# Transformer block: four gated token mixers, output projection, and feed-forward layer

A Trainium2 kernel in Tile, and a series of changes to it. Each change is traced through the code, then its result is given.

`stream` loads weights in chunks of 128 by 1024 and splits each into a rounded F32R part on ScalarE and a remainder on VectorE, so that `group_A` and `group_B` can form near-fp32 products from three F32R products summed in `acc` tiles of PSUM. `group_A` yields features on partitions, and `group_B` yields tokens on partitions for the gates and branch projections. RWKV, a linear recurrence, GLA and block-sparse attention each make a 512-wide output that `merge` projects, gates and adds into four `merged` tiles. The mixers' small matmuls use four `mp` PSUM slots and are interleaved with the weight stream through `extras` and the priority bands of `at`. The scheduler derives all semaphores from tile accesses and hands out the slots of each tag in code order.

## The inputs

The reference program's inputs, by name, type and shape:

~~~text
x: float32 [1, 256, 2048]
rel_bias: float32 [32, 4]
attn_norm: float32 [1, 2048]
ffn_norm: float32 [1, 2048]
w_in: float32 [1, 2048, 14044]
gla_w_gk: float32 [1, 16, 256]
gla_b_gk: float32 [1, 256]
gla_out_norm: float32 [1, 128]
lru_conv_w: float32 [1, 4, 512]
lru_conv_b: float32 [1, 512]
lru_w_a: float32 [1, 4, 128, 128]
lru_b_a: float32 [1, 512]
lru_w_i: float32 [1, 4, 128, 128]
lru_b_i: float32 [1, 512]
lru_lambda: float32 [1, 512]
nsa_cmp_pos: float32 [1, 32, 128]
nsa_cmp_k1: float32 [1, 4096, 128]
nsa_cmp_k2: float32 [1, 128, 128]
nsa_cmp_v1: float32 [1, 4096, 128]
nsa_cmp_v2: float32 [1, 128, 128]
nsa_q_norm: float32 [1, 128]
nsa_k_norm: float32 [1, 128]
rwkv_mu: float32 [1, 1984]
rwkv_w0: float32 [1, 512]
rwkv_w_lora: float32 [1, 96, 512]
rwkv_a0: float32 [1, 512]
rwkv_a_lora: float32 [1, 96, 512]
rwkv_g_lora: float32 [1, 256, 512]
rwkv_k_k: float32 [1, 512]
rwkv_k_a: float32 [1, 512]
rwkv_r_k: float32 [1, 8, 64]
rwkv_ln_w: float32 [1, 512]
rwkv_ln_b: float32 [1, 512]
w_branch: float32 [1, 4, 512, 2048]
w_out: float32 [1, 2048, 2048]
ffn_up: float32 [1, 2048, 11264]
ffn_conv_w: float32 [1, 3, 11264]
ffn_conv_b: float32 [1, 11264]
ffn_down: float32 [1, 5632, 2048]
~~~

## The kernel

This version passes the check below. Parts that the changes do not touch are left out, as marked.

~~~python
import math
from contextlib import contextmanager
import numpy as np
import concourse.bacc as bacc
import concourse.bass as bass
import concourse.tile as tile
from concourse import mybir
from concourse.bass_utils import run_bass_kernel_spmd
F32 = mybir.dt.float32
F32R = mybir.dt.float32r
U8 = mybir.dt.uint8
AF = mybir.ActivationFunctionType
ALU = mybir.AluOpType
MULT, ADD, SUB = ALU.mult, ALU.add, ALU.subtract
S = 256
D = 2048
P = 128
NB = 4
DFF = 5632
NEG = -1.0e30
C1 = -0.5 * math.exp(-0.5)
OFF = {}
# ... lines 23 to 31 left out
IN_TOTAL = _o
OFF["pad"] = (IN_TOTAL, 36)
FEAT_GROUPS = (
# ... lines 35 to 47 left out
WIDE = ("r", "gv", "nv")
FFN_PARTS = ((0, 8), (8, 15), (15, 22))
FEAT_W = {n: sum(OFF[m][1] for m in ms) for n, ms in FEAT_GROUPS}
PRM = {}
# ... lines 52 to 59 left out
NPRM = _o
CST = {}
# ... lines 62 to 68 left out
NCST = _o
def _t5_bucket(n):
    n = np.maximum(n, 0)
    nf = np.maximum(n, 1).astype(np.float32)
    large = 16 + (np.log(nf / np.float32(16)) / np.float32(math.log(128 / 16)) * np.float32(16)).astype(np.int32)
    large = np.minimum(large, 31)
    return np.where(n < 16, n, large)
def _constants():
    c = np.zeros((P, NCST), np.float32)
    def put(name, a, rows=slice(0, P)):
        o, w = CST[name]
        c[rows, o:o + w] = a
# ... lines 81 to 111 left out
    dist = 255 - np.arange(384)
    oh = np.zeros((33, 384), np.float32)
    for b in range(32):
        oh[b] = (_t5_bucket(dist) == b) & (dist >= 0)
    oh[32] = dist < 0
    z0 = np.repeat(np.stack([np.eye(32)[:, :16], np.eye(32)[:, 16:]], 0).reshape(2, 512), 64, 0).astype(np.float32)
    return c, gm.reshape(P, -1), z0, oh, hst.reshape(P, 512).astype(np.float32)
def _chunks(w):
    k, n = w.shape
    b = 1024 // n
    return np.ascontiguousarray(w.reshape(k // (b * P), b, P, n).transpose(0, 2, 1, 3)).reshape(k // (b * P), P, b * n)
def _halves(w):
    return _chunks(np.concatenate([w[:, o:o + 256] for o in range(0, w.shape[1], 256)], 0))
def _wide(w):
    return _chunks(np.concatenate([w[:, o:o + 512] for o in range(0, w.shape[1], 512)], 0))
def _layout(i):
    a = {}
    a["x"] = np.ascontiguousarray(i["x"][0].reshape(2, P, 2, 1024).transpose(0, 2, 1, 3)).reshape(4, P, 1024)
    a["xT"] = np.ascontiguousarray(i["x"][0].T.reshape(16, P, S).transpose(1, 0, 2))
    w_in = i["w_in"][0]
    for name, members in FEAT_GROUPS:
        w = np.concatenate([np.zeros((D, OFF[m][1]), np.float32) if m == "pad" else w_in[:, OFF[m][0]:OFF[m][0] + OFF[m][1]]
                            for m in members], 1)
        a["wf_" + name] = _chunks(w) if name in WIDE else _halves(w)
    mo = OFF["merge"][0]
    a["w_gate"] = _wide(w_in[:, mo:mo + 8192])
    a["w_branch"] = np.concatenate([_wide(i["w_branch"][0][n]) for n in range(4)], 0)
    a["w_out"] = _halves(i["w_out"][0])
    up = i["ffn_up"][0]
    a["w_up"] = _halves(np.concatenate([up[:, h * DFF + t * P:h * DFF + t * P + P] for t in range(44) for h in range(2)], 1))
    dn = i["ffn_down"][0]
    a["w_down"] = np.concatenate([_halves(dn[g0 * 256:g1 * 256]) for g0, g1 in FFN_PARTS], 0)
    prm = np.zeros((P, NPRM), np.float32)
    def put(name, vec):
        o, w = PRM[name]
        prm[:, o:o + w] = np.reshape(vec, (w, P)).T
# ... lines 148 to 197 left out
class Kern:
    def __init__(self, tc, A, pools):
        self.tc, self.nc, self.A = tc, tc.nc, A
        self.pools = pools
        self.nt = 0
    @contextmanager
    def at(self, band):
        tc = self.tc
        old = tc.cur_priority
        tc.cur_priority = self.bands.get(band, BAND[band])
        yield
        self.bands[band] = tc.cur_priority
        tc.cur_priority = old
    def sb(self, tag, shape, dt=F32, name=None):
        self.nt += 1
        return self.pools["m"].tile(list(shape), dt, tag=tag, bufs=BUFS[tag], name=f"{name or tag}_{self.nt}")
    def m4(self, name, a=4):
        t = self.sb("m4", [P, 1024], F32, name)
        return t.rearrange("p (a b) -> p a b", a=a)
    def ft(self, name, a=4):
        t = self.sb("ft", [P, 1024], F32, name)
        return t.rearrange("p (a b) -> p a b", a=a)
    def m2(self, name, a=2):
        t = self.sb("m2", [P, 512], F32, name)
        return t.rearrange("p (a b) -> p a b", a=a)
    def m1(self, name, a=4):
        t = self.sb("m1", [P, 256], F32, name)
        return t.rearrange("p (a b) -> p a b", a=a)
    def ps(self, name="mp"):
        self.nt += 1
        return self.pools["mp"].tile([P, 512], F32, tag="mp", name=f"{name}_{self.nt}")
    def sm(self, shape, name="sm"):
        self.nt += 1
        return self.pools["sm"].tile(list(shape), F32, tag=f"sm{self.nt}", bufs=1, name=f"{name}_{self.nt}")
    def col(self, name, j=0, n=1):
        o = PRM[name][0]
        return self.prm[:, o + j:o + j + n]
    def cst(self, name, rows=slice(0, P)):
        if name in self.plain:
            return self.plain[name]
        o, w = CST[name]
        return self.cstt[rows, o:o + w]
    def act(self, out, in_, func, scale=1.0, bias=0.0, **kw):
        return self.nc.scalar.activation(out, in_, func, bias=bias, scale=scale, **kw)
    def stt(self, out, in0, scalar, in1, op0, op1):
        return self.nc.vector.scalar_tensor_tensor(out, in0, scalar, in1, op0=op0, op1=op1)
    def tt(self, out, a, b, op, eng=None):
        return (eng or self.nc.vector).tensor_tensor(out, a, b, op=op)
    def ts(self, out, a, s1, s2, op0, op1=None, eng=None):
        if op1 is None:
            return (eng or self.nc.vector).tensor_scalar(out, a, s1, None, op0=op0)
        return (eng or self.nc.vector).tensor_scalar(out, a, s1, s2, op0=op0, op1=op1)
    def mm(self, out, lhsT, rhs, start=True, stop=True, **kw):
        return self.nc.tensor.matmul(out, lhsT, rhs, start=start, stop=stop, **kw)
    def stream(self, arr, c0, width, nblk):
        nc = self.nc
        nb, ns = 1024 // width, 512 // width
        for d in range(0, nblk, nb):
            if self.extras and not self.first and d % (self.every * nb) == 0:
                self.extras.pop(0)()
            self.nt += 1
            raw = self.pools["w"].tile([P, 1024], F32, tag="raw", bufs=BUFS["raw"], name=f"raw_{self.nt}")
            src = arr[c0 + d // nb]
            if self.first:
                with self.at("load"):
                    nc.sync.dma_start(raw[:, 0:512], src[:, 0:512])
                    nc.sync.dma_start(self.prm, self.A["prm"])
                self.extras.pop(0)()
                with self.at("load"):
                    nc.sync.dma_start(raw[:, 512:1024], src[:, 512:1024])
                self.first = False
            else:
                with self.at("load"):
                    nc.sync.dma_start(raw, src)
            for b in range(2):
                with self.at("split"):
                    self.nt += 1
                    wh = self.pools["w"].tile([P, 512], F32R, tag="wh", bufs=BUFS["wh"], name=f"wh_{self.nt}")
                    wl = self.pools["w"].tile([P, 512], F32R, tag="wl", bufs=BUFS["wl"], name=f"wl_{self.nt}")
                    rb = raw[:, b * 512:(b + 1) * 512]
                    nc.scalar.copy(wh, rb)
                    nc.vector.tensor_tensor(wl, rb, wh.bitcast(F32), op=SUB)
                for o in range(0, 512, width):
                    yield wh[:, o:o + width], wl[:, o:o + width]
    def acc(self):
        self.nt += 1
        t = self.pools["acc"].tile([P, 1024], F32, tag="acc", bufs=2, name=f"acc_{self.nt}")
        return t.rearrange("p (q h t) -> p q h t", q=2, h=2)
    def group_A(self, blocks, nblk, xk, cols=((0, 128), (128, 128)), tiles=None, one=False):
# ... lines 287 to 290 left out
        with self.at("big"):
            for kk in range(nblk):
                wh, wl = next(blocks)
                x = xk(kk).rearrange("p h (a i) -> p h i a", a=2)
                for q, (o, w) in enumerate(cols):
                    out = tiles[q][0:w].rearrange("p h (i a) -> p h i a", a=2)
                    m = self.mm(out[:, 0] if one else out, wh[:, o:o + w], x[:, 0] if one else x, start=(kk == 0), stop=False,
                                skip_group_check=True)
                    if self.pin:
                        self.tc.keep_in_program_order(m)
                        self.pin = False
                    if one:
                        self.mm(out[:, 0], wh[:, o:o + w], x[:, 1], start=False, stop=False, skip_group_check=True)
                    self.mm(out[:, 0 if one else 1], wl[:, o:o + w], x[:, 0], start=False, stop=(kk == nblk - 1), skip_group_check=True)
        return [t.rearrange("p h (i a) -> p h a i", a=2) for t in tiles] if ps is None else ps.rearrange(
            "p q h (i a) -> p q h a i", a=2)
    def group_B(self, blocks, nblk, xk, width):
        v = self.acc().rearrange("p q h t -> p q (h t)")
        with self.at("big"):
            for kk in range(nblk):
                wh, wl = (t.rearrange("p (a i) -> p i a", a=2) for t in next(blocks))
                x = xk(kk)
                for tt in range(2):
                    ss = slice(tt * P, tt * P + P)
                    for pi, (a, b) in enumerate(((0, wh), (0, wl), (1, wh))):
                        m = self.mm(v[:, tt, 0:width].rearrange("p (i a) -> p i a", a=2), x[:, a, ss], b, start=(kk == 0 and pi == 0),
                                    stop=(kk == nblk - 1 and pi == 2), skip_group_check=True)
                        if self.pin:
                            self.tc.keep_in_program_order(m)
                            self.pin = False
        return v[:, :, 0:width].rearrange("p t (i a) -> p t a i", a=2)
    def by_half(self, t):
        return t.rearrange("p q (a i) -> p q a i", a=2)
    def fold(self, dst, ps, rows=P):
        dst = self.by_half(dst)
        self.nc.scalar.copy(dst, ps[0:rows, :, 0])
        self.tt(dst, dst, ps[0:rows, :, 1], ADD)
    def pair(self, tag, name):
        return self.sb(tag, [P, 2, 2, 256], F32R, name)
    def split(self, tag, src, name):
        hi, lo = (self.sb(tag, list(src.shape), F32R, name) for _ in range(2))
        self.nc.scalar.copy(hi, src)
        self.tt(lo, src, hi.bitcast(F32), SUB)
        return hi, lo
    def mm3(self, out, a, b, start=True, stop=True):
        for i, (x, y) in enumerate(((0, 0), (0, 1), (1, 0))):
            self.mm(out, a[x], b[y], start=(start and i == 0), stop=(stop and i == 2))
    def hilo(self, src, scale=1.0, names="x", tag="hh"):
        res = []
        for g in range(2):
            t, v = self.pair(tag, names), src[:, 2 * g:2 * g + 2, :]
            self.act(t[:, :, 0, :], v, AF.Copy, scale=scale)
            self.stt(t[:, :, 1, :], v, scale, t[:, :, 0, :].bitcast(F32), MULT, SUB)
            res.append(t)
        return res
    def norm_split(self, src, gname, k0, dst):
        for a in range(src.shape[1]):
            gn = self.col(gname, k0 + a)
            self.act(dst[:, a, 0, :], src[:, a, :], AF.Copy, scale=gn)
            self.stt(dst[:, a, 1, :], src[:, a, :], gn, dst[:, a, 0, :].bitcast(F32), MULT, SUB)
    def norm_sum(self, src, acc=None):
        nc = self.nc
        sq = self.sb("th", [P, 4, 256], F32, "sq")
        self.act(sq, src, AF.Square)
        g = nc.gpsimd
        self.tt(sq[:, 0:2, :], sq[:, 0:2, :], sq[:, 2:4, :], ADD, g)
        red = self.m1("red", 1)[:, 0, :]
        self.tt(red, sq[:, 0, :], sq[:, 1, :], ADD, g)
        if acc is not None:
            self.tt(red, red, acc, ADD, g)
        return red
    def norm_tok(self):
# ... lines 363 to 378 left out
        rs = self.pools["c"].tile([P, 256], F32, tag="rs", bufs=1, name=f"rs_{self.nt}")
# ... lines 380 to 382 left out
    def norm_fin(self, red):
        nc = self.nc
        ps = self.ps("ss")
        with self.at("big"):
            self.mm(ps[:, 0:256], self.cst("ones"), red)
        rs = self.pools["c"].tile([P, 256], F32, tag="rs", bufs=1, name=f"rs_{self.nt}")
        rt = self.m1("rt", 1)
        self.act(rt[:, 0, :], ps[:, 0:256], AF.Sqrt, scale=1.0 / D, bias=self.cst("eps6"))
        nc.vector.reciprocal(rs, rt[:, 0, :])
        self.rs = rs
        self.rs4 = rs.unsqueeze(1).broadcast_to([P, 4, 256])
    def scaled(self, t, ps, rows=P):
        self.fold(t, ps, rows)
        self.tt(t, t, self.rs4[0:rows, 0:t.shape[1], :], MULT)
    def feat(self, name, hk):
# ... lines 398 to 401 left out
        if name in ("lg", "gqk", "gg", "nkv", "nq"):
            F = self.ft(name)
        else:
            with self.at("evac"):
                F = self.sb("th", [P, 4, 256], F32, "F")
# ... lines 407 to 414 left out
        for h in range(2):
            if name == "misc" and h == 0:
                ps = self.group_A(blocks, 16, hk, cols=((0, 124), (124, 96)))
                with self.at("evac"):
                    for q, rows in ((0, 124), (1, 96)):
                        self.scaled(F[0:rows, q:q + 1, :], ps[:, q:q + 1], rows)
            else:
                ps = self.group_A(blocks, 16, hk)
                with self.at("evac"):
                    self.scaled(F[:, 2 * h:2 * h + 2, :], ps)
            self.tick()
        return F
    def setup(self):
        nc, A = self.nc, self.A
        self.bands = {}
        self.extras = []
        self.first = True
        self.loras = []
        self.pin = False
        c = self.pools["c"]
        with self.at("load"):
            wz = self.sb("pk", [P, 256], F32, "wz")
            nc.vector.memset(wz, 0.0)
            ps = self.ps("wz")
            for n in range(5):
                self.mm(ps[:, 0:256], wz[:, 0:128], wz, start=(n == 0), stop=(n == 4))
        with self.at("load"):
            self.prm = c.tile([P, NPRM], F32, name="prm")
        xg, hl = [], []
        def piece(i):
# ... lines 445 to 449 left out
            with self.at("load"):
                for n in ((0, 1), (1, 2)) if i == 0 else ((0, 2),):
                    nc.sync.dma_start(xg[g][:, 2 * h + n[0]:2 * h + n[1], :], A["xT"][:, 2 * i + n[0]:2 * i + n[1], :])
            with self.at("split"):
                self.norm_split(xg[g][:, sl, :], "attn_g", 2 * i, hl[i])
        self.extras = [lambda i=i: piece(i) for i in range(8)]
        self.every = 1
        self.hl = hl
        ones, eps = c.tile([P, P], F32, name="ones"), c.tile([P, 1], F32, name="eps")
# ... lines 459 to 461 left out
        def consts():
            self.cstt = c.tile([P, NCST], F32, name="cstt")
            self.load_after(self.hl[7][0:1, 1, 1, 0:1], self.cstt, A["cst"])
        def tokens():
            self.xtok = []
            for n in range(4):
                t = self.sb("m4", [P, 1024], F32, "xtok")
                with self.at("load"):
                    self.tc.keep_in_program_order(nc.sync.dma_start(t, A["x"][n]))
                self.xtok.append(t)
        self.consts, self.tokens = consts, tokens
    def shift_evac(self, dst, ps, mu0, n, rows=P):
        for j in range(n):
            m, om = self.col("mu", mu0 + j), self.omu[:, mu0 + j:mu0 + j + 1]
            self.act(dst[0:rows, j, :], ps[0:rows, j, :], AF.Identity, scale=om[0:rows])
            self.stt(dst[0:rows, j, 1:], ps[0:rows, j, :255], m[0:rows], dst[0:rows, j, 1:], MULT, ADD)
# ... lines 478 to 500 left out
    def load_after(self, dep, dst, src):
        d = dst[0:1]
        while len(d.shape) > 2:
            d = d[:, 0]
        with self.at("load"):
            self.nc.gpsimd.tensor_copy(d[:, 0:1], dep)
            self.nc.sync.dma_start(dst, src)
    def lora_load(self, name, dep):
        t = self.sb("mg", [P, 2, 512], F32, name)
        self.load_after(dep[0:1, 0, 0:1], t, self.A[name].rearrange("p (a n) -> p a n", a=2))
        self.loras.append(t)
    def masks_load(self, dep):
        c, nc = self.pools["c"], self.nc
        self.gm = c.tile([P, 6, 64], U8, name="gm")
        self.hst = c.tile([P, 4, P], F32R, name="hst")
        gmf = self.m2("gmf", 8)[:, 0:6, :]
        hs = self.m2("hstf", 4)
        self.load_after(dep[0:1, 0, 0:1], gmf, self.A["gmask"].rearrange("p (l t) -> p l t", l=6))
        self.load_after(dep[0:1, 0, 0:1], hs, self.A["hst"].rearrange("p (j t) -> p j t", j=4))
        with self.at("mix"):
            nc.gpsimd.tensor_copy(self.gm, gmf)
            nc.vector.tensor_copy(self.hst, hs)
# ... lines 523 to 593 left out
        def pre(out, ps):
            self.ts(out, ps, 1e-24, None, ALU.max)
            self.act(out, out, AF.Sqrt)
        def post(jp, pb):
            self.tt(kk[:, 2 * jp:2 * jp + 2, :], kk[:, 2 * jp:2 * jp + 2, :], pb, MULT)
# ... lines 599 to 616 left out
    def rwkv_ops(self, c):
# ... lines 618 to 620 left out
        T = {}
# ... lines 622 to 632 left out
    def flat(self, t):
        return t.rearrange("p j s -> p (j s)")
    def rwkv_blocks(self, Ts):
        nc = self.nc
        H = (slice(0, 64), slice(64, 128))
        n = self.m4("N", 16)
        nd = self.pools["d"].tile([16, P, 64], F32, name="n_rows")
        zd = self.pools["d"].tile([2, 2, 16, 2, 32, 16], F32, name="z_rows")
# ... lines 641 to 657 left out
        for k in range(31):
            r, w = 31 - k, min(k + 1, 16)
            t = tmp[:, 0:r * w].rearrange("p (r w) -> p r w", r=r)
            self.tt(t, nb[:, k + 1:, k:k + 1].broadcast_to([P, r, w]), zb[:, k:k + 1, 0:w].broadcast_to([P, r, w]), MULT)
            self.tt(zb[:, k + 1:, 0:w], zb[:, k + 1:, 0:w], t, ADD)
        y = self.m4("Zb", 16)
# ... lines 664 to 671 left out
    def rwkv_corners(self):
        nc = self.nc
        n, y = self.rw_n, self.rw_zb
        z = self.m4("Z", 16)
        self.tc.keep_in_program_order(nc.vector.transpose(self.flat(z), self.flat(y)))
        ps1 = self.ps("P").rearrange("p (u s) -> p u s", u=16)
        pp = self.m2("pp", 16)
        lo, hi = slice(0, 32), slice(32, 64)
        for u in range(16):
            for o in (0, 64):
                self.mm(ps1[o:o + 32, u, :], n[o + 32:o + 64, u, lo], z[o + 32:o + 64, u, hi], tile_position=(o + 32, o))
        ps2 = self.ps("ZP").rearrange("p (u s) -> p u s", u=16)
        for o, eng in ((0, nc.scalar.copy), (64, nc.vector.tensor_copy)):
            r = slice(o, o + 32)
            eng(pp[r], ps1[r])
            for u in range(16):
                self.mm(ps2[r, u, :], y[r, u, lo], pp[r, u, :], tile_position=(o, o))
            eng(z[r, :, hi], ps2[r])
        self.rw_z = z
    def rwkv_pre(self, c, T):
        nc = self.nc
        ar, bk = T["ar"], T["bk"]
        cs = slice(c * 64, c * 64 + 64)
        H = (slice(0, 64), slice(64, 128))
        mt = self.sb("m4", [P, 2, 4, 128], F32, "mt")
        mask = self.cst("mM").unsqueeze(1).broadcast_to([P, 4, 128])
        pm = [self.ps("M") for _ in range(2)]
        for j in range(4):
            for par in range(2):
                h = H[par]
                m = self.mm(pm[par][:, j * 128:(j + 1) * 128], bk[h, j, par:par + 2, :].rearrange("p a b -> p (a b)"),
                            ar[h, j, :, :].rearrange("p a b -> p (a b)"))
                if j or par:
                    self.tc.keep_in_program_order(m)
        for par in range(2):
            self.tt(mt[:, par], pm[par].rearrange("p (j t) -> p j t", j=4), mask, MULT)
        T["mt"] = mt
        T["z"], T["mt"] = self.rw_z[:, 4 * c:4 * c + 4, :], mt
        uv = self.sb("m2", [P, 4, 2, 64], F32, "uv")
        nc.gpsimd.memset(uv[0:64, :, 0, :], 0.0)
        nc.gpsimd.memset(uv[64:128, :, 1, :], 0.0)
        idn = self.cst("ident")
        for par in range(2):
            for f in range(2):
# ... lines 716 to 720 left out
        if c < 3:
            ec = self.rw_ec[:, :, c:c + 1]
            ht = self.sb("m4", [P, 4, 3, 64], F32, "ht")
            self.tt(ht[:, :, 0:2, :].rearrange("p j a s -> p j (a s)"), bk[:, :, 0:2, :].rearrange("p j a s -> p j (a s)"),
                    ec.broadcast_to([P, 4, 128]), MULT)
            nc.scalar.copy(ht[64:128, :, 2, :], ht[64:128, :, 0, :])
            tk = self.sb("m2", [P, 2, 4, 64], F32, "tk")
            pt = [self.ps("TK")[:, 0:256].rearrange("p (j d) -> p j d", j=4) for _ in range(2)]
            for j in range(4):
                for par in range(2):
                    h = H[par]
                    m = nc.tensor.transpose(pt[par][:, j, :], ht[h, j, par:par + 2, :].rearrange("p a b -> p (a b)"), idn[h, h])
                    if j or par:
                        self.tc.keep_in_program_order(m)
            for par in range(2):
                nc.scalar.copy(tk[:, par], pt[par])
            T["tk"] = tk
        return T
    def rwkv_chain(self, c, T, st):
        nc = self.nc
        H = (slice(0, 64), slice(64, 128))
        ar, mt, z, uv = T["ar"], T["mt"], T["z"], T["uv"]
        g4 = lambda n: self.ps(n)[:, 0:256].rearrange("p (j s) -> p j s", j=4)
        heads = [(j, par, H[par]) for j in range(4) for par in range(2)]
        ps = g4("G")
        for j, par, h in heads:
            self.mm(ps[h, j, :], mt[:, par, j, 0:64], uv[:, j, par, :], start=(j == 0), stop=(st is None), skip_group_check=True)
        if st is not None:
            for j, par, h in heads:
                self.mm(ps[h, j, :], ar[h, j, 0, :], st[h, j, :], start=False, stop=True, skip_group_check=True)
        g = self.m1("G")
        nc.scalar.copy(g, ps)
        ps = g4("U")
        for j in range(4):
# ... lines 755 to 786 left out
        def head_sums(name, pair):
            ps = self.ps(name)
            for q in range(2):
                for i in range(2):
                    self.mm(ps[:, q * 256:(q + 1) * 256], bd, pair[:, q, i, :], start=(i == 0), stop=(i == 1))
            return ps.rearrange("p (q t) -> p q t", q=2)
# ... lines 793 to 798 left out
        def pre(out, ps):
            self.act(out, ps, AF.Sqrt, scale=1.0 / 64, bias=self.cst("epsln"))
        def post(jp, pb):
            for q in range(2):
                j = 2 * jp + q
                self.stt(yc[:, j, :], yc[:, j, :], self.col("ln_w", j), pb[:, q, :], MULT, MULT)
# ... lines 805 to 815 left out
    def rwkv_head(self):
        self.rwkv_kk()
        self.rw_ec = self.sm([P, 4, 4], "ec")
        self.nc.vector.tensor_copy(self.rw_ec, self.ein[:, :, 63:256:64])
        self.rw_T = [self.rwkv_ops(c) for c in range(4)]
        self.rwkv_blocks(self.rw_T)
    def rwkv(self):
        Ts = self.rw_T
        self.rw_y = self.m4("rw_y")
        self.rwkv_pre(0, Ts[0])
        st = None
        for c in range(4):
            if c < 3:
                self.rwkv_pre(c + 1, Ts[c + 1])
            st = self.rwkv_chain(c, Ts[c], st)
        return self.rwkv_post()
    def gelu2(self, out, x, tmp):
        self.act(tmp, x, AF.Square)
        self.ts(tmp, tmp, 0.044715, 1.0, MULT, ADD)
        self.tt(tmp, tmp, x, MULT)
        self.act(tmp, tmp, AF.Tanh, scale=math.sqrt(2.0 / math.pi))
        self.stt(out, tmp, 1.0, x, ADD, MULT)
    def lru_in(self, name, ps):
        if name == "lx":
            xc = self.ft("xc")
            for j in range(4):
                self.act(xc[:, j, :], ps[:, j, :], AF.Identity, scale=self.col("conv_w", 12 + j), bias=self.col("conv_b", j))
                for k in (2, 1, 0):
                    d = 3 - k
                    self.stt(xc[:, j, d:], ps[:, j, :S - d], self.col("conv_w", 4 * k + j), xc[:, j, d:], MULT, ADD)
            self.lr_xc = xc
        else:
            self.lr_g = ps
# ... lines 849 to 937 left out
    def pinned(self, fn):
        mm = self.mm
        def one(*a, **kw):
            return self.tc.keep_in_program_order(mm(*a, **kw))
        self.mm = one
        res = fn()
        self.mm = mm
        self.pin = True
        return res
    def gla(self):
        nc = self.nc
        H = (slice(0, 64), slice(64, 128))
# ... lines 950 to 955 left out
        def scores(Q, K):
            out = [self.ps("gs")[:, 0:256].rearrange("p (a t) -> p a t", a=4) for _ in range(2)]
            for j in range(2):
                for tl in range(2):
                    for odd in range(2):
                        for par in range(2):
                            o = odd ^ par
                            sl = slice(tl * 128 + 64 * o, tl * 128 + 64 * o + 64)
                            self.mm(out[par][H[o], 2 * j + tl, :], K[H[par], j, sl], Q[H[par], j, sl])
            return out
        def operands(lv):
            m = 1 << lv
            bv = b.rearrange("p j (n m) -> p (j n) m", m=2 * m)
            e = self.m2("ge")
            ev = e.rearrange("p j (n m) -> p (j n) m", m=2 * m)
            self.tt(ev, bv, bv[:, :, m - 1:m].broadcast_to([P, 256 // m, 2 * m]), SUB)
            self.act(e, e, AF.Abs)
            self.act(e, e, AF.Exp, scale=-1.0 / 16)
            qe = self.m4("qe")
            self.tt(qe.rearrange("p (a j) t -> p a j t", a=2), qk.rearrange("p (a j) t -> p a j t", a=2),
                    e.unsqueeze(1).broadcast_to([P, 2, 2, 256]), MULT)
            return qe
        qes = [operands(0)]
        ps = self.pinned(lambda: scores(qk[:, 0:2, :], qk[:, 2:4, :]))
        for par in range(2):
            self.tt(st[par], ps[par], idb, MULT)
        qes.append(operands(1))
        blk, st = st, [self.m2("gst", 4) for _ in range(2)]
        for par in range(2):
            nc.gpsimd.memset(st[par][64:128, :, 0:64], 0.0)
        sx = self.m2("gsx", 4)
        for lv in range(8):
            yield
            qe = qes[lv]
            if lv < 6:
                qes.append(operands(lv + 2))
            if lv == 6:
                py = [self.ps("gy")[0:64, 0:256].rearrange("p (a t) -> p a t", a=4) for _ in range(2)]
                def cross():
                    for j in range(2):
                        for tl in range(2):
                            s0 = tl * 128
                            for par in range(2):
                                h = H[par]
                                self.mm(py[par][:, 2 * j + tl, :], qe[h, 2 + j, s0:s0 + 64], qe[h, j, s0 + 64:s0 + 128])
                self.pinned(cross)
                for par in range(2):
                    nc.vector.tensor_copy(st[par][0:64, :, 64:128], py[par])
            elif lv < 6:
                ps = self.pinned(lambda: scores(qe[:, 0:2, :], qe[:, 2:4, :]))
                mask = self.gm[:, lv:lv + 1, :].broadcast_to([P, 4, 64])
                for par in range(2):
                    nc.vector.copy_predicated(blk[par], mask, ps[par])
# ... lines 1009 to 1013 left out
                def far():
                    for j in range(2):
                        for par in range(2):
                            h = H[par]
                            self.mm(px[par][:, j, :], qe[h, 2 + j, 0:128], qe[h, j, 128:256])
# ... lines 1019 to 1024 left out
        for j in range(2):
            ps = self.ps("go")
            for par in range(2):
# ... lines 1028 to 1030 left out
                self.mm(pq[:, 0:128], v[:, 0, vs], st[par][:, 2 * j, :])
                self.mm(pq[:, 128:256], v[:, 0, vs], sx[:, 2 * par + j, :], start=True, stop=False)
                self.mm(pq[:, 128:256], v[:, 1, vs], st[par][:, 2 * j + 1, :], start=False, stop=True)
            nc.scalar.copy(o[:, 2 * j:2 * j + 2, :], ps.rearrange("p (q t) -> p q t", q=2))
        sq = self.m4("gosq")
        self.act(sq, o, AF.Square)
        hg = self.sm([P, 1], "hg")
        self.ts(hg, self.col("gla_g"), 0.5, None, MULT)
        def pre(out, ps):
            self.act(out, ps, AF.Sqrt, scale=1.0 / 128, bias=self.cst("eps6"))
        def post(jp, pb):
            sl = slice(2 * jp, 2 * jp + 2)
            self.tt(o[:, sl, :], o[:, sl, :], pb, MULT)
        gs = self.cst("gs")
        self.head_norm(sq, gs, pre, post)
        self.stt(o, o, hg, self.gl_g, MULT, MULT)
        self.ya = self.hilo(o, names="ya", tag="yh")
    def nsa_bias(self):
        nc = self.nc
        oh = self.sb("m4", [P, 1024], F32, "oh")
        nc.gpsimd.dma_start(oh[0:33, 0:388], self.A["oh"])
        ohr = self.sb("m2", [P, 512], F32R, "ohr")
        nc.scalar.copy(ohr[0:33, 0:384], oh[0:33, 0:384])
        tab = self.split("bdr", oh[0:33, 384:388], "rel")
        dr = self.pools["d"].tile([128, 4, 384], F32, name="bias_rows")
        for hp in range(2):
            row = self.m4("row", 1)[:, 0, 0:768].rearrange("p (h s) -> p h s", h=2)
            for q in range(2):
                h = 2 * hp + q
                ps = self.ps("rb")
                for i, t in enumerate(tab):
                    self.mm(ps[:, 0:384], t[:, h:h + 1].broadcast_to([33, P]), ohr[0:33, 0:384], start=(i == 0), stop=(i == 1))
                (nc.scalar.copy if q else nc.vector.tensor_copy)(row[:, q, :], ps[:, 0:384])
            nc.gpsimd.dma_start(dr[:, 2 * hp:2 * hp + 2, :], row)
        tz = self.m4("tz")
        src = bass.AP(tensor=dr.tensor, offset=dr.offset + 127, ap=[[4 * 384 - 1, 128], [384, 4], [1, 256]])
        nc.gpsimd.dma_start(tz, src)
        self.ns_tz = tz
# ... lines 1069 to 1073 left out
    def nsa_gates(self):
        g = self.sm([P, 2, 12], "gate")
        ps = self.ps("gt")
        for tt in range(2):
            self.nc.tensor.transpose(ps[:, tt * 124:tt * 124 + 124], self.pk[0:124, tt * 128:(tt + 1) * 128], self.cst("ident")[0:124, 0:124])
        for tt in range(2):
            self.act(g[:, tt, :], ps[:, tt * 124 + 112:tt * 124 + 124], AF.Tanh, scale=0.5)
        self.ts(g, g, 0.5, 0.5, MULT, ADD)
        self.ns_g = g
# ... lines 1083 to 1109 left out
    def nsa_blocks(self):
# ... lines 1111 to 1114 left out
        def part(w, qr, X):
            with self.at("load"):
                self.nt += 1
                rv = self.pools["w"].tile([P, 8, 128], F32, tag="raw", bufs=BUFS["raw"], name=f"raw_{self.nt}")
# ... lines 1119 to 1125 left out
        for w in range(2):
            X = self.m2("cx", 1)[:, 0, 0:480].rearrange("p (l n) -> p l n", l=32)
# ... lines 1128 to 1137 left out
    def nsa_compress(self):
# ... lines 1139 to 1171 left out
        self.mm(p2[:, 0:15], self.cst("ones"), sc)
        rk = self.m2("krt")
        self.act(rk.rearrange("p a t -> p (a t)"), p1, AF.Sqrt, scale=1.0 / 128, bias=self.cst("eps6"))
        rc = self.sm([P, 15], "kcr")
# ... lines 1176 to 1185 left out
    def nsa(self):
        nc = self.nc
        q, rq, kn, kc, vc, v, tz = self.ns_q, self.ns_rq, self.ns_kn, self.ns_kc, self.ns_vc, self.ns_v, self.ns_tz
        AX = mybir.AxisListType.X
        y = self.m4("nsy")
        idn = self.cst("ident")
        vs, ks = self.split("ops", v, "v"), self.split("ops", kn, "kn")
        ps = self.ps("nc").rearrange("p (a n) -> p a n", n=64)
        lc = self.sm([P, 8, 15], "lc")
        for tt in range(2):
            for h in range(4):
                i = 4 * tt + h
                self.mm(ps[:, i, 0:15], q[:, h, tt * 128:(tt + 1) * 128], kc)
                self.stt(lc[:, i, :], ps[:, i, 0:15], rq[:, i:i + 1], self.ns_bc[:, tt, h, :], MULT, ADD)
        mx, sm3 = self.sm([P, 8], "mx"), self.sm([P, 8, 3], "sums")
        nc.vector.tensor_reduce(mx, lc, axis=AX, op=ALU.max)
        self.tt(lc, lc, mx.unsqueeze(2).broadcast_to([P, 8, 15]), SUB)
        self.act(lc, lc, AF.Exp)
        mc = self.cst("mc").rearrange("p (t n) -> p t n", t=2).unsqueeze(2).broadcast_to([P, 2, 4, 15])
        self.tt(lc.rearrange("p (t h) n -> p t h n", t=2), lc.rearrange("p (t h) n -> p t h n", t=2), mc, MULT)
        nc.vector.tensor_reduce(sm3[:, :, 0], lc, axis=AX, op=ADD)
# ... lines 1207 to 1209 left out
        for tt in range(2):
            L = 128 * (tt + 1)
            bo = 0 if tt else 128
            pts = []
            for h in range(4):
# ... lines 1215 to 1222 left out
                for a in range(2):
                    self.act(pt[:, a, :], pt[:, a, :], AF.Exp, bias=nm[:, i, a:a + 1], accum_out=sm3[:, i, 1 + a:2 + a])
                pts.append(pt)
            ws = w[:, 4 * tt:4 * tt + 4, :]
            nc.vector.reciprocal(ws, sm3[:, 4 * tt:4 * tt + 4, :])
            self.tt(ws, ws, self.ns_g[:, tt, :].rearrange("p (g h) -> p h g", g=3), MULT)
            lt = lc[:, 4 * tt:4 * tt + 4, :]
            self.tt(lt, lt, ws[:, :, 0:1].broadcast_to([P, 4, 15]), MULT)
            for h in range(4):
                for a in range(2):
                    self.act(pts[h][:, a, :], pts[h][:, a, :], AF.Copy, scale=ws[:, h, 1 + a:2 + a])
            srcs = [(None, 0)] + [(a, s) for a in range(2) for s in range(tt + 1)]
            po = self.ps("no")
            for n, (a, st) in enumerate(srcs):
                pp = self.ps("ptp").rearrange("p (h t) -> p h t", h=4)
                rows = 15 if a is None else 128
                for h in range(4):
                    src = lt[:, h, :] if a is None else pts[h][:, a, st * 128:(st + 1) * 128]
                    nc.tensor.transpose(pp[0:rows, h, :], src, idn)
                if a is None:
                    pT = self.m2("pT", 4)
                    nc.scalar.copy(pT[0:rows], pp[0:rows])
                    self.mm(po, vc[0:15, :], pT[0:rows].rearrange("p h t -> p (h t)"), start=(n == 0), stop=False)
                else:
                    cs = slice(a * 128, (a + 1) * 128)
                    self.mm3(po, [t[:, st, cs] for t in vs], self.split("m2", pp.rearrange("p h t -> p (h t)"), "pT"),
                             start=False, stop=(n == len(srcs) - 1))
            nc.vector.tensor_copy(y[:, :, tt * 128:(tt + 1) * 128], po.rearrange("p (h t) -> p h t", h=4))
        return y
    def gates(self, th, blocks, hk):
        v = self.group_B(blocks, 16, hk, 512)
        with self.at("evac"):
            for tt in range(2):
                self.act(self.by_half(th)[:, tt], v[:, tt], AF.Tanh, scale=self.hrtok[:, tt:tt + 1])
    def branch(self, n, cg, yk, th, first):
        v = self.group_B(self.stream(self.A["w_branch"], 8 * n + 2 * cg, 512, 4), 4, yk, 512)
        with self.at("evac"):
            if first:
                self.merged[cg] = self.sb("mg", [P, 2, 512], F32, f"merged{cg}")
            m, t = self.merged[cg], self.by_half(th)
            for tt in range(2):
                self.stt(self.by_half(m if first else th)[:, tt], t[:, tt], 1.0, v[:, tt], ADD, MULT)
                if not first:
                    self.tt(m[:, tt], m[:, tt], th[:, tt], ADD)
    def turned(self, src):
# ... lines 1268 to 1279 left out
    def tick(self, most=0):
        if len(self.pending) > most:
            self.pending.pop(0)()
    def pairs(self, hl):
        return lambda kk: hl[kk // 2][:, kk % 2]
    def full(self, out):
# ... lines 1286 to 1288 left out
        def feats(names, fn):
            for n in names:
                ps = self.feat(n, hk)
                if n == "r":
                    def norm(ps=ps, fn=fn):
                        with self.at("evac"):
                            self.norm_tok()
                            fn("r", ps)
                        self.lora_load("lora", self.rw_r)
                    self.extras = [self.consts, self.tokens, lambda: None, norm]
                    continue
                self.every = 2
                with self.at("evac"):
                    fn(n, ps)
                if n == "k":
                    self.lora_load("g_lora", self.rw_k)
                    self.masks_load(self.rw_k)
        self.merged, self.pending = [None] * 4, []
        def merge(n, y, first=False, then=None):
            yk = self.pairs(y)
            blocks = self.stream(self.A["w_gate"], n * 32, 512, 64)
            for cg in range(4):
                with self.at("evac"):
                    th = self.sb("th", [P, 2, 512], F32, "th")
                self.gates(th, blocks, hk)
                self.pending.append(lambda cg=cg, th=th: self.branch(n, cg, yk, th, first))
                self.tick(1)
                if then and cg == 1:
                    with self.at("mix"):
                        then()
        feats(("r", "k", "misc"), self.rwkv_in)
        with self.at("mix"):
            self.rwkv_lora()
            self.rwkv_head()
# ... lines 1323 to 1325 left out
        feats(("v",), self.rwkv_in)
        merge(1, y, True, self.rwkv_corners)
        with self.at("mix"):
            y = self.hilo(self.rwkv(), names="yd", tag="yh")
        feats(("gqk", "gv", "gg"), self.gla_in)
        with self.at("mix"):
            self.gla_decay()
        steps = self.gla()
        def step():
            with self.at("mix"):
                next(steps, None)
        self.extras = [step] * 12
        self.every = 3
        merge(3, y)
        self.pin = False
        for _ in steps:
            pass
        y = self.ya
        self.extras = []
        feats(("nkv",), self.nsa_in)
        with self.at("mix"):
            self.nsa_blocks()
        feats(("nq", "nv"), self.nsa_in)
        while self.extras:
            self.extras.pop(0)()
        self.pin = False
        with self.at("mix"):
            self.nsa_bias()
# ... lines 1354 to 1429 left out
BAND = {"load": 0, "split": 1_000_000, "evac": 2_000_000, "mix": 3_000_000, "big": 4_000_000}
BUFS = {"raw": 5, "wh": 6, "wl": 6, "hh": 8, "m4": 8, "fd": 1, "ft": 3, "mg": 4, "yh": 2, "ops": 4, "m2": 4, "m1": 4, "st": 2, "bdr": 3,
        "pk": 1, "xa": 1, "xg": 1, "th": 2}
def open_pools(tc, stack):
    e = stack.enter_context
    return {
        "c": e(tc.tile_pool(name="c", bufs=1)),
        "sm": e(tc.tile_pool(name="sm", bufs=1)),
        "w": e(tc.tile_pool(name="w", bufs=1)),
        "m": e(tc.tile_pool(name="m", bufs=1)),
        "mp": e(tc.tile_pool(name="mp", bufs=4, space=bass.MemoryType.PSUM)),
        "acc": e(tc.tile_pool(name="acc", bufs=2, space=bass.MemoryType.PSUM)),
        "d": e(tc.tile_pool(name="d", bufs=1, space=bass.MemoryType.DRAM)),
    }
def kernel(**inputs):
    from contextlib import ExitStack
    arrays = _layout({k: np.asarray(v) for k, v in inputs.items()})
    nc = bacc.Bacc("TRN2", target_bir_lowering=False, num_devices=1)
    A = {n: nc.dram_tensor("in_" + n, a.shape, mybir.dt.from_np(a.dtype), kind="ExternalInput").ap() for n, a in arrays.items()}
    out = nc.dram_tensor("out", (P, 16, S), F32, kind="ExternalOutput").ap()
    with tile.TileContext(nc, schedule_with_timeline_sim=True) as tc, ExitStack() as stack:
        Kern(tc, A, open_pools(tc, stack)).full(out)
    r = run_bass_kernel_spmd(nc, [{"in_" + n: a for n, a in arrays.items()}], core_ids=[0])
    o = np.asarray(r.results[0]["out"])
    return np.ascontiguousarray(o.transpose(2, 1, 0).reshape(1, S, D))
~~~

## The check

Each version is built for the chip and then run in the instruction-level simulator with its race detector on. The run must end, and the outputs must be finite and agree with the reference within bounds. A version can fail by a data race (a PSUM bank conflict among them), a semaphore race, a deadlock, NaN or inf, wrong values, a read of memory that it has not written, or a refusal by the build. The simulator fills memory that was never written with NaN and refuses most reads of bytes that still belong to an earlier tile. Tile gives a tile its slot at its first write; tiles of one tag take their slots in the order in which the code first writes them, while other ready work may be reordered; a deadlock over slots is found when the kernel is built.

## Change 1, to the kernel above

~~~diff
--- before.py
+++ after.py
@@ -122,8 +122,6 @@
     return np.ascontiguousarray(w.reshape(k // (b * P), b, P, n).transpose(0, 2, 1, 3)).reshape(k // (b * P), P, b * n)
 def _halves(w):
     return _chunks(np.concatenate([w[:, o:o + 256] for o in range(0, w.shape[1], 256)], 0))
-def _wide(w):
-    return _chunks(np.concatenate([w[:, o:o + 512] for o in range(0, w.shape[1], 512)], 0))
 def _layout(i):
     a = {}
     a["x"] = np.ascontiguousarray(i["x"][0].reshape(2, P, 2, 1024).transpose(0, 2, 1, 3)).reshape(4, P, 1024)
@@ -134,8 +132,8 @@
                             for m in members], 1)
         a["wf_" + name] = _chunks(w) if name in WIDE else _halves(w)
     mo = OFF["merge"][0]
-    a["w_gate"] = _wide(w_in[:, mo:mo + 8192])
-    a["w_branch"] = np.concatenate([_wide(i["w_branch"][0][n]) for n in range(4)], 0)
+    a["w_gate"] = _halves(w_in[:, mo:mo + 8192])
+    a["w_branch"] = np.concatenate([_halves(i["w_branch"][0][n]) for n in range(4)], 0)
     a["w_out"] = _halves(i["w_out"][0])
     up = i["ffn_up"][0]
     a["w_up"] = _halves(np.concatenate([up[:, h * DFF + t * P:h * DFF + t * P + P] for t in range(44) for h in range(2)], 1))
~~~

The change deletes `_wide` and packs `w_gate` and `w_branch` with `_halves`, which cuts columns in groups of 256 rather than 512. Two things are to be checked: whether each 512-column block that `stream` yields to `group_B` holds 512 neighbouring columns of one k-block, and whether the chunk offsets `n * 32` and `8 * n + 2 * cg` select the intended chunks of the repacked arrays.

`_chunks` lays `b = 1024 // n` k-blocks side by side in one chunk. Under `_halves` n is 256, so a chunk holds four k-blocks of the same 256 columns. `stream` at width 512 takes `rb = raw[:, b * 512:(b + 1) * 512]` and yields it whole. In `gates`, block kk below 8 is therefore columns 0 to 255 of k-block 2kk beside the same columns of k-block 2kk+1. Blocks 8 to 15 repeat this for columns 256 to 511. `group_B` multiplies block kk by `xk(kk)` as if it were 512 columns of k-block kk. Block 1, for example, pairs weight rows of k-blocks 2 and 3 with activations of k-block 1.

The 2048 rows of `w_gate` make 16 k-blocks, four chunks per 256 columns and eight per 512, so `n * 32` still starts the right gate. For `w_branch`, four k-blocks make one chunk per 256 columns, and `8 * n + 2 * cg` also points correctly. Sizes and bounds are unchanged, so nothing is refused. The right chunks are read with the wrong inner order, and every gate and branch sum in `merged` is wrong.

Verdict: it gives wrong values.

Result: the version gave wrong values.

~~~text
output 0 (1, 256, 2048): relative error 1.202e+00 (under 2e-2 is asked for); farthest at (0, 158, 1086): -26.360950469970703 for 11.268477439880371
~~~

## Change 2, to the kernel above

~~~diff
--- before.py
+++ after.py
@@ -253,7 +253,8 @@
         nc = self.nc
         nb, ns = 1024 // width, 512 // width
         for d in range(0, nblk, nb):
-            if self.extras and not self.first and d % (self.every * nb) == 0:
+            self.chunk += 1
+            if self.extras and not self.first and self.chunk % self.every == 0:
                 self.extras.pop(0)()
             self.nt += 1
             raw = self.pools["w"].tile([P, 1024], F32, tag="raw", bufs=BUFS["raw"], name=f"raw_{self.nt}")
@@ -332,7 +333,9 @@
         self.nc.scalar.copy(hi, src)
         self.tt(lo, src, hi.bitcast(F32), SUB)
         return hi, lo
-    def mm3(self, out, a, b, start=True, stop=True):
+    def mm3(self, out, a, b, start=True, stop=True, turns=False):
+        if turns:
+            out, b = out.rearrange("p (i a) -> p i a", a=2), [t.rearrange("p (a i) -> p i a", a=2) for t in b]
         for i, (x, y) in enumerate(((0, 0), (0, 1), (1, 0))):
             self.mm(out, a[x], b[y], start=(start and i == 0), stop=(stop and i == 2))
     def hilo(self, src, scale=1.0, names="x", tag="hh"):
@@ -429,6 +432,7 @@
         self.bands = {}
         self.extras = []
         self.first = True
+        self.chunk = 0
         self.loras = []
         self.pin = False
         c = self.pools["c"]
@@ -679,7 +683,9 @@
         lo, hi = slice(0, 32), slice(32, 64)
         for u in range(16):
             for o in (0, 64):
-                self.mm(ps1[o:o + 32, u, :], n[o + 32:o + 64, u, lo], z[o + 32:o + 64, u, hi], tile_position=(o + 32, o))
+                m = self.mm(ps1[o:o + 32, u, :], n[o + 32:o + 64, u, lo], z[o + 32:o + 64, u, hi], tile_position=(o + 32, o))
+                if u == 0:
+                    self.tc.keep_in_program_order(m)
         ps2 = self.ps("ZP").rearrange("p (u s) -> p u s", u=16)
         for o, eng in ((0, nc.scalar.copy), (64, nc.vector.tensor_copy)):
             r = slice(o, o + 32)
@@ -984,6 +990,8 @@
         for par in range(2):
             nc.gpsimd.memset(st[par][64:128, :, 0:64], 0.0)
         sx = self.m2("gsx", 4)
+        for _ in range(2):
+            yield
         for lv in range(8):
             yield
             qe = qes[lv]
@@ -1190,6 +1198,7 @@
         y = self.m4("nsy")
         idn = self.cst("ident")
         vs, ks = self.split("ops", v, "v"), self.split("ops", kn, "kn")
+        vcs = self.split("st", vc[0:15, :], "vc")
         ps = self.ps("nc").rearrange("p (a n) -> p a n", n=64)
         lc = self.sm([P, 8, 15], "lc")
         for tt in range(2):
@@ -1240,9 +1249,7 @@
                     src = lt[:, h, :] if a is None else pts[h][:, a, st * 128:(st + 1) * 128]
                     nc.tensor.transpose(pp[0:rows, h, :], src, idn)
                 if a is None:
-                    pT = self.m2("pT", 4)
-                    nc.scalar.copy(pT[0:rows], pp[0:rows])
-                    self.mm(po, vc[0:15, :], pT[0:rows].rearrange("p h t -> p (h t)"), start=(n == 0), stop=False)
+                    self.mm3(po, vcs, self.split("m2", pp[0:rows].rearrange("p h t -> p (h t)"), "pT"), stop=False, turns=True)
                 else:
                     cs = slice(a * 128, (a + 1) * 128)
                     self.mm3(po, [t[:, st, cs] for t in vs], self.split("m2", pp.rearrange("p h t -> p (h t)"), "pT"),
@@ -1313,7 +1320,7 @@
                 self.gates(th, blocks, hk)
                 self.pending.append(lambda cg=cg, th=th: self.branch(n, cg, yk, th, first))
                 self.tick(1)
-                if then and cg == 1:
+                if then and cg == 2:
                     with self.at("mix"):
                         then()
         feats(("r", "k", "misc"), self.rwkv_in)
@@ -1334,7 +1341,7 @@
         def step():
             with self.at("mix"):
                 next(steps, None)
-        self.extras = [step] * 12
+        self.extras = [step] * 14
         self.every = 3
         merge(3, y)
         self.pin = False
~~~

The change paces `extras` by a running chunk count, delays `rwkv_corners` and the `gla` levels, and passes the compressed-value product through `mm3` with `turns=True`. Two things are to be checked: whether all products accumulated in `po` share the column order that the copy into `y` reads, and whether the `st` slots taken by `vcs` are free when it is first written.

With `turns=True`, `mm3` views `po` as `p (i a)` and the split `pT` as `p (a i)`, so source column a·256 + i lands at column 2i + a. Head h, token t is source column 128h + t. Head 0, token 64 lands at column 128, and head 2, token 0 at column 1. The first of these matmuls has `start` set and writes all 512 columns. The window and selected products call `mm3` without `turns`, so theirs stay at 128h + t. The Trainium skill's page "PSUM — Partial Sum Buffer" says a later matmul without `start` adds wherever the written bit is set, so both layouts are summed column by column.

The copy reads `po.rearrange("p (h t) -> p h t", h=4)`. It takes column 128 as head 1, token 0 and column 1 as head 0, token 1. Only columns 0 and 511 receive their own compressed term.

`split` makes two tiles for `vcs`, and `BUFS` has `"st": 2`, so both parts fit at once. Slots settle when they are written, not where their product lands. `y` carries compressed terms of other tokens and heads.

Verdict: it gives wrong values.

Result: the version gave wrong values.

~~~text
output 0 (1, 256, 2048): relative error 1.247e-01 (under 2e-2 is asked for); farthest at (0, 162, 442): -0.3040468096733093 for -5.288271903991699
~~~

## Change 3, to the kernel above

~~~diff
--- before.py
+++ after.py
@@ -253,7 +253,8 @@
         nc = self.nc
         nb, ns = 1024 // width, 512 // width
         for d in range(0, nblk, nb):
-            if self.extras and not self.first and d % (self.every * nb) == 0:
+            self.chunk += 1
+            if self.extras and not self.first and self.chunk % self.every == 0:
                 self.extras.pop(0)()
             self.nt += 1
             raw = self.pools["w"].tile([P, 1024], F32, tag="raw", bufs=BUFS["raw"], name=f"raw_{self.nt}")
@@ -429,6 +430,7 @@
         self.bands = {}
         self.extras = []
         self.first = True
+        self.chunk = 0
         self.loras = []
         self.pin = False
         c = self.pools["c"]
@@ -679,7 +681,9 @@
         lo, hi = slice(0, 32), slice(32, 64)
         for u in range(16):
             for o in (0, 64):
-                self.mm(ps1[o:o + 32, u, :], n[o + 32:o + 64, u, lo], z[o + 32:o + 64, u, hi], tile_position=(o + 32, o))
+                m = self.mm(ps1[o:o + 32, u, :], n[o + 32:o + 64, u, lo], z[o + 32:o + 64, u, hi], tile_position=(o + 32, o))
+                if u == 0:
+                    self.tc.keep_in_program_order(m)
         ps2 = self.ps("ZP").rearrange("p (u s) -> p u s", u=16)
         for o, eng in ((0, nc.scalar.copy), (64, nc.vector.tensor_copy)):
             r = slice(o, o + 32)
@@ -984,6 +988,8 @@
         for par in range(2):
             nc.gpsimd.memset(st[par][64:128, :, 0:64], 0.0)
         sx = self.m2("gsx", 4)
+        for _ in range(2):
+            yield
         for lv in range(8):
             yield
             qe = qes[lv]
@@ -1313,7 +1319,7 @@
                 self.gates(th, blocks, hk)
                 self.pending.append(lambda cg=cg, th=th: self.branch(n, cg, yk, th, first))
                 self.tick(1)
-                if then and cg == 1:
+                if then and cg == 2:
                     with self.at("mix"):
                         then()
         feats(("r", "k", "misc"), self.rwkv_in)
@@ -1334,7 +1340,7 @@
         def step():
             with self.at("mix"):
                 next(steps, None)
-        self.extras = [step] * 12
+        self.extras = [step] * 14
         self.every = 3
         merge(3, y)
         self.pin = False
~~~

The change paces `extras` by a running chunk count, adds two empty `gla` steps, moves `rwkv_corners` to `cg == 2`, and keeps its first matmuls in program order. Two things are to be checked: whether the new pacing still runs each extra before its results are needed, and whether the ordered `rwkv_corners` matmuls can issue without waiting on a slot that later work frees.

The `piece` entries and the list `[self.consts, self.tokens, lambda: None, norm]` are popped while `self.every` is 1, where the old and the new test hold at every chunk. In `merge(3, y)` the gate stream has 32 chunks and the three branches ticked there have two each. Of these 38, every third pops a `step`, so 12 or 13 of the 14 run. `for _ in steps: pass` finishes the generator before `y = self.ya`, and `while self.extras:` empties any list queued after it before `nsa_bias`. Each result exists before its reader. The `yh` pair that `hilo` writes at the end of `gla` waits for the branches that still read the old pair; those branches do not read `self.ya`, so that wait can end.

`then` runs in the third of four passes, so `self.rw_z` is set before `self.rwkv()`. Between the passes `cg == 1` and `cg == 2`, `gates` and `branch` use `th`, `raw`, `wh`, `wl`, `acc` and `mg`. `rwkv_corners` takes `m4`, `m2` and two of the four `mp` slots, so the later pass leaves it the same slots as the earlier one. The two kept matmuls read `n` and `z`, and `z` comes from a transpose of `self.rw_zb`, made in `rwkv_head`. Their waits point at earlier code only.

Verdict: it passes the check.

Result: the version passed the check.

## Change 4, on top of change 3

~~~diff
--- before.py
+++ after.py
@@ -333,7 +333,9 @@
         self.nc.scalar.copy(hi, src)
         self.tt(lo, src, hi.bitcast(F32), SUB)
         return hi, lo
-    def mm3(self, out, a, b, start=True, stop=True):
+    def mm3(self, out, a, b, start=True, stop=True, turns=False):
+        if turns:
+            out, b = out.rearrange("p (i a) -> p i a", a=2), [t.rearrange("p (a i) -> p i a", a=2) for t in b]
         for i, (x, y) in enumerate(((0, 0), (0, 1), (1, 0))):
             self.mm(out, a[x], b[y], start=(start and i == 0), stop=(stop and i == 2))
     def hilo(self, src, scale=1.0, names="x", tag="hh"):
@@ -681,9 +683,7 @@
         lo, hi = slice(0, 32), slice(32, 64)
         for u in range(16):
             for o in (0, 64):
-                m = self.mm(ps1[o:o + 32, u, :], n[o + 32:o + 64, u, lo], z[o + 32:o + 64, u, hi], tile_position=(o + 32, o))
-                if u == 0:
-                    self.tc.keep_in_program_order(m)
+                self.mm(ps1[o:o + 32, u, :], n[o + 32:o + 64, u, lo], z[o + 32:o + 64, u, hi], tile_position=(o + 32, o))
         ps2 = self.ps("ZP").rearrange("p (u s) -> p u s", u=16)
         for o, eng in ((0, nc.scalar.copy), (64, nc.vector.tensor_copy)):
             r = slice(o, o + 32)
@@ -703,10 +703,8 @@
         for j in range(4):
             for par in range(2):
                 h = H[par]
-                m = self.mm(pm[par][:, j * 128:(j + 1) * 128], bk[h, j, par:par + 2, :].rearrange("p a b -> p (a b)"),
-                            ar[h, j, :, :].rearrange("p a b -> p (a b)"))
-                if j or par:
-                    self.tc.keep_in_program_order(m)
+                self.mm(pm[par][:, j * 128:(j + 1) * 128], bk[h, j, par:par + 2, :].rearrange("p a b -> p (a b)"),
+                        ar[h, j, :, :].rearrange("p a b -> p (a b)"))
         for par in range(2):
             self.tt(mt[:, par], pm[par].rearrange("p (j t) -> p j t", j=4), mask, MULT)
         T["mt"] = mt
@@ -733,9 +731,7 @@
             for j in range(4):
                 for par in range(2):
                     h = H[par]
-                    m = nc.tensor.transpose(pt[par][:, j, :], ht[h, j, par:par + 2, :].rearrange("p a b -> p (a b)"), idn[h, h])
-                    if j or par:
-                        self.tc.keep_in_program_order(m)
+                    nc.tensor.transpose(pt[par][:, j, :], ht[h, j, par:par + 2, :].rearrange("p a b -> p (a b)"), idn[h, h])
             for par in range(2):
                 nc.scalar.copy(tk[:, par], pt[par])
             T["tk"] = tk
@@ -1196,6 +1192,7 @@
         y = self.m4("nsy")
         idn = self.cst("ident")
         vs, ks = self.split("ops", v, "v"), self.split("ops", kn, "kn")
+        vcs = self.split("st", vc[0:15, :], "vc")
         ps = self.ps("nc").rearrange("p (a n) -> p a n", n=64)
         lc = self.sm([P, 8, 15], "lc")
         for tt in range(2):
@@ -1246,14 +1243,13 @@
                     src = lt[:, h, :] if a is None else pts[h][:, a, st * 128:(st + 1) * 128]
                     nc.tensor.transpose(pp[0:rows, h, :], src, idn)
                 if a is None:
-                    pT = self.m2("pT", 4)
-                    nc.scalar.copy(pT[0:rows], pp[0:rows])
-                    self.mm(po, vc[0:15, :], pT[0:rows].rearrange("p h t -> p (h t)"), start=(n == 0), stop=False)
+                    self.mm3(po, vcs, self.split("m2", pp[0:rows].rearrange("p h t -> p (h t)"), "pT"), stop=False, turns=True)
                 else:
                     cs = slice(a * 128, (a + 1) * 128)
                     self.mm3(po, [t[:, st, cs] for t in vs], self.split("m2", pp.rearrange("p h t -> p (h t)"), "pT"),
-                             start=False, stop=(n == len(srcs) - 1))
-            nc.vector.tensor_copy(y[:, :, tt * 128:(tt + 1) * 128], po.rearrange("p (h t) -> p h t", h=4))
+                             start=False, stop=(n == len(srcs) - 1), turns=True)
+            nc.vector.tensor_copy(y[:, :, tt * 128:(tt + 1) * 128].rearrange("p (a h) t -> p a h t", a=2),
+                                  po.rearrange("p (h t a) -> p a h t", h=2, a=2))
         return y
     def gates(self, th, blocks, hk):
         v = self.group_B(blocks, 16, hk, 512)
~~~

The change drops `keep_in_program_order` from matmuls and transposes in `rwkv_corners` and `rwkv_pre`, and moves the `po` products to split operands with interleaved columns. Two things are to be checked: whether the `mm3` outputs and the copy into `y` agree on the column order of `po`, and whether the unpinned instructions can be reordered without a slot deadlock or PSUM conflict.

Every product into `po` now passes `turns=True`, so source column a·256 + i lands at 2i + a. With head 2a + h and token t, i is 128h + t and the landing column is 2(128h + t) + a. The copy reads `"p (h t a) -> p a h t"`, the same column, and writes `"p (a h) t -> p a h t"`, head 2a + h. The compressed product comes first with `start` true on its first matmul, and the rest add. Its `pT` pair takes two `m2` tiles, as each later source already does, and `vcs` takes two against `"st": 2`, a tag that no other printed line takes. The orders agree.

The matmuls of `pm` and `ps1` and the transposes of `pt` are single groups on disjoint columns or quadrants. The Trainium skill's page "PSUM — Partial Sum Buffer" says a starting matmul clears bits, not data, so any order leaves the same sums. In `rwkv_pre` the two row halves write separate `mp` tiles; in `rwkv_corners` they write quadrants 0 and 2. Slots of a tag still go in code order, so dropping order edges removes waits and adds none. No circle can close.

Verdict: it passes the check.

Result: the version passed the check.

## Change 5, on top of change 4

~~~diff
--- before.py
+++ after.py
@@ -683,7 +683,9 @@
         lo, hi = slice(0, 32), slice(32, 64)
         for u in range(16):
             for o in (0, 64):
-                self.mm(ps1[o:o + 32, u, :], n[o + 32:o + 64, u, lo], z[o + 32:o + 64, u, hi], tile_position=(o + 32, o))
+                m = self.mm(ps1[o:o + 32, u, :], n[o + 32:o + 64, u, lo], z[o + 32:o + 64, u, hi], tile_position=(o + 32, o))
+                if u == 0:
+                    self.tc.keep_in_program_order(m)
         ps2 = self.ps("ZP").rearrange("p (u s) -> p u s", u=16)
         for o, eng in ((0, nc.scalar.copy), (64, nc.vector.tensor_copy)):
             r = slice(o, o + 32)
@@ -703,8 +705,10 @@
         for j in range(4):
             for par in range(2):
                 h = H[par]
-                self.mm(pm[par][:, j * 128:(j + 1) * 128], bk[h, j, par:par + 2, :].rearrange("p a b -> p (a b)"),
-                        ar[h, j, :, :].rearrange("p a b -> p (a b)"))
+                m = self.mm(pm[par][:, j * 128:(j + 1) * 128], bk[h, j, par:par + 2, :].rearrange("p a b -> p (a b)"),
+                            ar[h, j, :, :].rearrange("p a b -> p (a b)"))
+                if j or par:
+                    self.tc.keep_in_program_order(m)
         for par in range(2):
             self.tt(mt[:, par], pm[par].rearrange("p (j t) -> p j t", j=4), mask, MULT)
         T["mt"] = mt
@@ -731,7 +735,9 @@
             for j in range(4):
                 for par in range(2):
                     h = H[par]
-                    nc.tensor.transpose(pt[par][:, j, :], ht[h, j, par:par + 2, :].rearrange("p a b -> p (a b)"), idn[h, h])
+                    m = nc.tensor.transpose(pt[par][:, j, :], ht[h, j, par:par + 2, :].rearrange("p a b -> p (a b)"), idn[h, h])
+                    if j or par:
+                        self.tc.keep_in_program_order(m)
             for par in range(2):
                 nc.scalar.copy(tk[:, par], pt[par])
             T["tk"] = tk
~~~

The change restores `keep_in_program_order` on the `u == 0` matmuls of `rwkv_corners` and on all but the first matmul and transpose of each `rwkv_pre` group. Two things are to be checked: whether the ordered `rwkv_corners` matmuls can issue at `cg == 2` without a circular wait over `mp` or `m4` slots, and whether the ordered `rwkv_pre` instructions depend only on work that can finish before them.

At `cg == 2` the code before `rwkv_corners` is three `gates` calls and two branches, whose PSUM tiles come from pool `acc`. The kept matmuls write `ps1`, and `ps1` with `ps2` takes two of the four `mp` slots. They read `n` and `z`. The `m4` slot of `z` is taken by its transpose, which is kept in order in the version it starts from too and reads `self.rw_zb` from `rwkv_head`. The gate and branch matmuls ahead read neither `ps1` nor `z`. All waits run backward, so no circle forms over `mp` or `m4`.

In `rwkv_pre` the kept matmuls read `bk` and `ar`, made by `rwkv_ops` before `merge(1, y, True, self.rwkv_corners)`. They fill the two `pm` tiles, which the two masking multiplies into `mt` then release. The kept transposes read `ht`, written just above them by a multiply and a ScalarE copy. `rwkv_pre(c + 1, Ts[c + 1])` stands before `rwkv_chain(c, Ts[c], st)`, and its inputs come from no chain. With `rw_z`, `rw_y`, two `mt` and one `ht`, the tiles that the printed lines keep through the loop take five of eight `m4` slots; two `uv` and two `tk` fit the four of `m2`. The ordered work can finish.

Verdict: it passes the check.

Result: the version passed the check.
